# A change to a kernel

A Trainium2 kernel in Tile. Each change is traced through the code before it is run; then its result is given, and at the end why.

## The inputs

From the reference program:

~~~python
D_MODEL = 1024
BATCH = 1
SEQ = 512
DEPTH = 2
N_EVEN = (DEPTH + 1) // 2
N_ODD = DEPTH // 2
HEAD_DIM = 64
ATT_HEADS = D_MODEL // (2 * HEAD_DIM)
ATT_WIDTH = ATT_HEADS * HEAD_DIM
ROPE_DIM = HEAD_DIM // 4
ROPE_THETA = 500000.0
DILATED_BRANCHES = ((128, 1), (512, 4), (2048, 16))
ATT_BLOCK = 128
NEG_INF = -1e30
SSM_WIDTH = D_MODEL - ATT_WIDTH
SSM_GROUP = 16
SSM_GROUPS = SSM_WIDTH // SSM_GROUP
SSM_STATE = 64
EVEN_IN = 3 * ATT_WIDTH + SSM_WIDTH
LRU_WIDTH = D_MODEL
LRU_BLOCKS = 4
LRU_BLOCK_DIM = LRU_WIDTH // LRU_BLOCKS
CONV_WIDTH = 4
RG_C = 8.0
FFN_HIDDEN = -(-8 * D_MODEL // (3 * 256)) * 256
NORM_EPS = 1e-6
kernel_name = 'hybrid_dilated_attn_s5_rglru_block'
~~~

The reference program's inputs, by name, type and shape:

~~~text
x: float32 [1, 512, 1024]
positions: int32 [1, 512]
norm_mix_pre: float32 [2, 1024]
norm_mix_post: float32 [2, 1024]
norm_ffn_pre: float32 [2, 1024]
norm_ffn_post: float32 [2, 1024]
ev_w_in: float32 [1, 1024, 2048]
ev_w_out: float32 [1, 1024, 1024]
s5_a_re: float32 [1, 32, 64]
s5_a_im: float32 [1, 32, 64]
s5_log_dt: float32 [1, 32]
s5_b_re: float32 [1, 32, 64, 16]
s5_b_im: float32 [1, 32, 64, 16]
s5_c_re: float32 [1, 32, 16, 64]
s5_c_im: float32 [1, 32, 16, 64]
s5_d: float32 [1, 32, 16]
s5_w_glu: float32 [1, 512, 512]
od_w_in: float32 [1, 1024, 2048]
od_w_out: float32 [1, 1024, 1024]
rg_conv_w: float32 [1, 4, 1024]
rg_conv_b: float32 [1, 1024]
rg_w_r: float32 [1, 4, 256, 256]
rg_b_r: float32 [1, 1024]
rg_w_i: float32 [1, 4, 256, 256]
rg_b_i: float32 [1, 1024]
rg_lam: float32 [1, 1024]
ffn_w_gate: float32 [2, 1024, 2816]
ffn_w_up: float32 [2, 1024, 2816]
ffn_w_down: float32 [2, 2816, 1024]
~~~

## The kernel

This version passes the check below. Parts that the changes do not touch are left out, as marked.

~~~python
import heapq
import math
from contextlib import ExitStack
import numpy as np
import concourse.bass as bass
import concourse.tile as tile
from concourse import mybir
from concourse._compat import with_exitstack
F32 = mybir.dt.float32
F32R = mybir.dt.float32r
I32 = mybir.dt.int32
AF = mybir.ActivationFunctionType
ALU = mybir.AluOpType
PSUM = bass.MemoryType.PSUM
DRAM = bass.MemoryType.DRAM
P = 128
S = 512
D = 1024
NF = D // P
NT = S // P
HID = 2816
NH = HID // P
HEADS = 8
HD = 64
RH = 8
EPS = 1e-6
SG = 32
SP = 64
CH = 16
TC = 8
NK = S // TC
MAGIC = 12582912.0
S5_FIRST = 8000.0
S5_STEP = 9000.0
EV_TAIL = 4
EXTRA = 10
NORM_CS = (1400.0, 3000.0)
NORM_BC = (1500.0, 3000.0)
NORM_F = 1000.0
NDVE = 1
AT_D = 2
GLU_G = 11
GLU_P = 15
TURN = (12000.0, 12000.0)
# ... lines 45 to 48 left out
XSQ = 0
LOAD_B = 0.0
GELU_A = 0.7978845608028654
GELU_B = 0.044715
def _split_const(v, bits):
    m, e = math.frexp(v)
    return math.ldexp(math.floor(math.ldexp(m, bits)), e - bits)
TWO_PI = 2.0 * math.pi
# ... lines 57 to 59 left out
PI_F = float(np.nextafter(np.float32(math.pi), np.float32(0)))
C_ID = 0
C_BIAS = C_ID + P
C_JR = C_BIAS + 512
C_FREQ = C_JR + 9
C_EYE16 = C_FREQ + RH
C_N = C_EYE16 + CH
# ... lines 67 to 89 left out
):
    nc = tc.nc
    dve, act, pool = nc.vector, nc.scalar, nc.gpsimd
    sb = ctx.enter_context(tc.tile_pool(name="sb", bufs=1))
    psum = ctx.enter_context(tc.tile_pool(name="psum", bufs=1, space=PSUM))
    dr = ctx.enter_context(tc.tile_pool(name="dr", bufs=1, space=DRAM))
    def dump(name, ap):
        if dbg is not None and name in dbg:
            nc.sync.dma_start(dbg[name], ap)
    sets = {}
    def share(**kw):
        for k, v in kw.items():
            sets[k] = list(v)
    def bank(name, use="main"):
        q = sets[use]
        q.append(q.pop(0))
        return psum.tile([P, 512], F32, tag=f"bank{q[-1]}", name=name)
    def side(name):
        return bank(name, "side")
# ... lines 109 to 112 left out
    def start(gen, delay=0.0):
        heapq.heappush(steps, (clock[0] + delay, seq[0], gen))
        seq[0] += 1
    def step_one():
        due, _, gen = heapq.heappop(steps)
        clock[0] = max(clock[0], due)
        try:
            start(gen, next(gen))
        except StopIteration:
            pass
    def tick():
        while steps and steps[0][0] <= clock[0]:
            step_one()
    def drain():
        while steps:
            step_one()
    in_order = [False]
    pe_order = [False]
    ready = set()
    def seq_of(ins):
        if in_order[0]:
            tc.keep_in_program_order(ins)
    class Products:
        def matmul(self, o, lhsT, rhs, start, stop, **kw):
            self.pin(nc.tensor.matmul(o, lhsT=lhsT, rhs=rhs, start=start, stop=stop, **kw))
            n = 1
            for s in rhs.shape[1:]:
                n *= s
            clock[0] += max(n, 128) * 4 / 2.4 if rhs.dtype == F32 else n / 2.4
        def pin(self, ins):
            if in_order[0] or pe_order[0]:
                tc.keep_in_program_order(ins)
        def transpose(self, o, i, ident):
            self.pin(nc.tensor.transpose(o, i, ident))
            clock[0] += P * 2 / 2.4
    pe = Products()
    HT = S // 2
    HS = [slice(0, HT), slice(HT, S)]
    places = [(sb, f"w{i}") for i in range(22)]
    retired = set()
    def place(nm, dtype, base=None):
        p = next(p for p in places if base is None or p[0] is base)
        places.remove(p)
        return p[0].tile([P, S], dtype, tag=p[1], name=nm), p
    def give(ps):
        places.extend(p for p in ps if p not in retired)
    def shaped(t, n):
        return t.rearrange("p (k n) -> p k n", n=n)
    class Raw:
        def __init__(self, nk, n, nm, src=None, base=None):
            self.n, self.step = n, S // n
            self.parts, self.places = [], []
            for i in range(0, nk, self.step):
                t, p = place(f"wraw_{nm}_{i}", F32, base)
                self.parts.append(shaped(t, n))
                self.places.append(p)
                if src is not None:
                    nc.sync.dma_start(self.parts[-1], src[:, i:i + self.step])
        def free(self):
            give(self.places)
    class Chunk:
        def __init__(self, raw, nm, alloc=None, view=None, base=None, eng=None):
            n, self.step = raw.n, raw.step
            eng = eng or dve
            self.places, self.parts = [], []
            for i, src in enumerate(raw.parts):
                pair = []
                for q in ("hi", "lo"):
                    if alloc is not None:
                        t = alloc(f"w{q}_{nm}_{i}")
                    else:
                        t, p = place(f"w{q}_{nm}_{i}", F32R, base)
                        self.places.append(p)
# ... lines 186 to 188 left out
                if view is None:
                    act.activation(hi, src, AF.Copy)
                    eng.tensor_tensor(lo, src, hi.bitcast(F32), op=ALU.subtract)
                else:
                    for j in range(self.step):
                        r = src[:, j].rearrange("p (q g c) -> p q g c", g=8, c=CH)
# ... lines 195 to 197 left out
        def __call__(self, k):
            hi, lo = self.parts[k // self.step]
            return hi[:, k % self.step], lo[:, k % self.step]
        def free(self):
            give(self.places)
    def wchunk(src, nk, n, nm, **kw):
        return Chunk(Raw(nk, n, nm, src), nm, **kw)
    def wcols(w, c0, nk, nm, **kw):
        return wchunk(w[:, c0:c0 + P].rearrange("(k p) n -> p k n", p=P), nk, P, nm, **kw)
    def wrows(w, k0, nk, c0, nm, **kw):
        return wchunk(w[k0 * P:(k0 + nk) * P, c0:c0 + 512].rearrange("(k p) n -> p k n", p=P), nk, 512, nm, **kw)
    def wrows_cg(w, k0, nk, c0, nm, **kw):
        raw = Raw(nk, 512, nm)
        for k in range(nk):
            nc.sync.dma_start(raw.parts[k][:, 0], w[(k0 + k) * P:(k0 + k + 1) * P, c0:c0 + 512].rearrange(
                "(g c) n -> c g n", c=CH))
        return Chunk(raw, nm, **kw)
    def mm3(o, a, bhi, blo, first, last, **kw):
        ahi, alo = a
        pe.matmul(o, lhsT=ahi, rhs=bhi, start=first, stop=False, **kw)
        pe.matmul(o, lhsT=ahi, rhs=blo, start=False, stop=False, **kw)
        pe.matmul(o, lhsT=alo, rhs=bhi, start=False, stop=last, **kw)
        tick()
    cst = sb.tile([P, C_N], F32, name="cst")
    nc.sync.dma_start(cst[:, 0:P], consts[:, 0:P])
    tab_cm = tc.tile_pool(name="s5tab", bufs=1)
    tabp = tab_cm.__enter__()
    first_cm = tc.tile_pool(name="first", bufs=1)
    fp = first_cm.__enter__()
    xtok = [fp.tile([P, D], F32, name=f"xtok{t}") for t in range(NT)]
    vecs = [fp.tile([SP, P], F32, name=f"vec{i}") for i in range(2)]
    def load_x(t, h):
        s = slice(h * 512, h * 512 + 512)
        nc.sync.dma_start(xtok[t][:, s], x[0, t * P:(t + 1) * P, s])
    vcol = {}
    def load_vecs(i, lst):
        row = 0
        for nm, ap in lst:
            f = ap.flatten_outer_dims() if len(ap.shape) > 2 else ap
            n = int(np.prod(ap.shape)) // P
            pool.dma_start(vecs[i][row:row + n, :], f.rearrange("a (b c) -> (a b) c", c=P))
            vcol[nm] = i * SP + row
            row += n
        assert row == SP
    def s5_first():
        rows = fp.tile([SG, 4, SP], F32, name="s5rows")
        dt = fp.tile([P, SG], F32, name="s5dt0")
        nc.scalar.dma_start(dt, s5_log_dt.partition_broadcast(P))
        for i in range(2):
            nc.scalar.dma_start(rows[:, i, :], s5_a_re[0])
            nc.scalar.dma_start(rows[:, 2 + i, :], s5_a_im[0])
        nc.scalar.dma_start(cst[:, C_JR:], consts[:, C_JR:])
        s5_raw.update(rows=rows, dt=dt)
    def s5_loads():
        drow = fp.tile([SG, CH], F32, name="s5drow")
        nc.sync.dma_start(drow, s5_d[0])
        cc = [fp.tile([P, 4, 2, SP], F32, name=f"s5cc{i}") for i in range(2)]
        for i, src in enumerate((s5_c_re, s5_c_im)):
            for h in range(2):
                nc.sync.dma_start(cc[i][:, :, h, :], src[0].rearrange("(t g) c p -> (g c) t p", t=4))
        s5_raw.update(drow=drow, cc=cc)
# ... lines 259 to 272 left out
    posi = sb.tile([NT, P], I32, name="posi")
    nc.sync.dma_start(posi, positions.rearrange("o (t p) -> (o t) p", p=P))
    ident = cst[:, C_ID:C_ID + P]
    ones = sb.tile([P, P], F32, name="ones")
    dve.memset(ones, 1.0)
    neghalf = sb.tile([P, NT], F32, name="neghalf")
    dve.memset(neghalf, -0.5)
    halfpi = sb.tile([P, 1], F32, name="halfpi")
    dve.memset(halfpi, math.pi / 2)
    magic = sb.tile([P, 2], F32, name="magic")
    dve.memset(magic[:, 0:1], MAGIC)
    dve.memset(magic[:, 1:2], -MAGIC)
    sgn = sb.tile([P, 1], F32, name="sgn")
    dve.memset(sgn[0:SP], 1.0)
    dve.memset(sgn[SP:P], -1.0)
    cols = sb.tile([P, P], F32, name="cols")
    def turn_vecs(i, a=0, n=SP):
        b = bank(f"vps{i}{a}", "turned")
        pe.transpose(b[:, 0:n], vecs[i][0:n], ident[0:n, 0:n])
        dve.tensor_copy(cols[:, i * SP + a:i * SP + n], b[:, a:n])
    def col(nm, i):
        r = vcol[nm] + i
        return cols[:, r:r + 1]
    turn_vecs(0, 0, NF)
    def rstd_of(ssum, n, nm, mark=lambda ins: None, eps=None, keep=None):
        t = sb.tile([P, n], F32, tag="rs_t", bufs=2, name=f"rst_{nm}")
        y = sb.tile([P, n], F32, tag="rs_y", bufs=2, name=f"rsy_{nm}")
        if eps is None:
            mark(dve.tensor_scalar(t, ssum, 1.0 / D, EPS, op0=ALU.mult, op1=ALU.add))
        else:
            mark(dve.scalar_tensor_tensor(t, ssum, 1.0 / D, eps, op0=ALU.mult, op1=ALU.add))
        mark(pool.tensor_tensor(y, t, neghalf[:, 0:n], op=ALU.pow))
        if keep is not None:
            dve.tensor_scalar(keep, t, EPS, None, op0=ALU.mult)
        return y
    def col_sums(srcs, t0, n, nm, use="side"):
        b = bank(f"cs_{nm}", use)
        for t in range(n):
            ss = srcs(t0 + t)
            for i, s in enumerate(ss):
                pe.matmul(b[:, t:t + 1], lhsT=s, rhs=ones[:, 0:1], start=(i == 0), stop=(i == len(ss) - 1))
        return b[:, 0:n]
    def bcast_row(r, n, nm, use="side"):
        b = bank(f"bc_{nm}", use)
        for t in range(n):
            pe.matmul(b[:, t * P:(t + 1) * P], lhsT=r[:, t:t + 1].to_broadcast([P, P]), rhs=ident, start=True, stop=True)
        return b[:, 0:n * P]
    def bcast_sb(r, nm, use="side"):
        b = bcast_row(r, NT, nm, use)
        o = sb.tile([P, S], F32, tag="bcast", bufs=1, name=f"bcs_{nm}")
        act.activation(o, b, AF.Copy)
        return o
    xT = [sb.tile([P, S], F32, tag="xT", bufs=NF, name=f"xT_{f}") for f in range(NF)]
    def xg_tiles(nm):
        return ([sb.tile([P, S], F32R, tag="xh", bufs=NF, name=f"xh_{nm}{f}") for f in range(NF)],
                [sb.tile([P, S], F32R, tag="xl", bufs=NF, name=f"xl_{nm}{f}") for f in range(NF)])
    def out_proj(wget, ks, yh, yl, pname, layer, nm, otile, gname, glayer, ntail, tail_alloc, early, eng0=None,
# ... lines 330 to 332 left out
        acc = sb.tile([P, S], F32, tag="sqacc", bufs=2, name=f"oacc_{nm}")
# ... lines 334 to 342 left out
        for i in range(4):
            t = otile(i, f"o_{nm}{i}")
            dve.tensor_copy(t, banks[i])
            if i == 0:
                act.activation(acc, banks[i], AF.Square)
            else:
                q = sb.tile([P, S], F32, tag="sq", bufs=2, name=f"osq_{nm}{i}")
                act.activation(q, banks[i], AF.Square)
                dve.tensor_tensor(acc, acc, q, op=ALU.add)
            o.append(t)
# ... lines 353 to 371 left out
        share(next=(nb,))
        nsum = bank(f"ns_{nm}", "next")
        def next_sums(h, fs, q):
            for i, f in enumerate(fs):
                for t in range(2):
                    c = 2 * h + t
                    pe.pin(nc.tensor.matmul(nsum[:, c:c + 1], lhsT=q[:, i * HT + t * P:i * HT + (t + 1) * P],
                                            rhs=ones[:, 0:1], start=(c == 0 and f == 0), stop=(f == NF - 1),
                                            skip_group_check=True))
        def norm_half(h):
            def srcs(t):
                return [acc[:, t * P:(t + 1) * P], acc2[h][:, t % 2 * P:(t % 2 + 1) * P]]
            yield NORM_CS[h]
            cs = col_sums(srcs, 2 * h, 2, f"{nm}{h}")
            r = rstd_of(cs, 2, f"{nm}{h}", seq_of, None if eps is None else eps[:, 2 * h:2 * h + 2])
            yield NORM_BC[h]
            row = bcast_row(r, 2, f"{nm}{h}")
            late = []
            def split_lo():
                f = late.pop(0)
                seq_of(dve.scalar_tensor_tensor(xl[f][:, HS[h]], xT[f][:, HS[h]], col(gname, glayer * NF + f),
                                                xh[f][:, HS[h]].bitcast(F32), op0=ALU.mult, op1=ALU.subtract))
            for f in range(NF):
                oh, xf = o[f][:, HS[h]], xT[f][:, HS[h]]
                seq_of(dve.scalar_tensor_tensor(oh, oh, col(pname, layer * NF + f), row, op0=ALU.mult, op1=ALU.mult))
                if late and late[0] < max(NDVE, f - 1):
                    split_lo()
                if f < NDVE:
                    seq_of(dve.tensor_tensor(xf, xf, oh, op=ALU.add))
                else:
                    pool.tensor_tensor(xf, xf, oh, op=ALU.add)
                seq_of(act.activation(xh[f][:, HS[h]], xf, AF.Copy, scale=col(gname, glayer * NF + f)))
                if f % 2 == 0:
                    q = sb.tile([P, S], F32, tag="sqacc" if h else "sq", bufs=2, name=f"nsq_{nm}{h}{f}")
                seq_of(act.activation(q[:, HS[f % 2]], xf, AF.Square))
                late.append(f)
                if f % 2 and f > 1:
                    next_sums(h, (f - 3, f - 2), qlast)
                if f % 2:
                    qlast = q
                ready.update((h, q) for q in range(late[0]))
                yield NORM_F
            next_sums(h, (NF - 2, NF - 1), qlast)
            while late:
                split_lo()
            ready.update((h, q) for q in range(NF))
        in_order[0] = True
        for h in range(2):
            for i in range(4):
                b = bank(f"op_{nm}2{h}{i}")[:, 0:HT]
                for j in range(ntail):
                    k = ks[n - ntail + j]
# ... lines 424 to 426 left out
                q = sb.tile([P, HT], F32, tag="sqh", bufs=2, name=f"oqs_{nm}{h}{i}")
                seq_of(dve.tensor_tensor(oh, oh, b, op=ALU.add))
                seq_of(act.activation(q, oh, AF.Square))
                if i < 3:
                    seq_of(dve.tensor_tensor(acc[:, HS[h]], acc[:, HS[h]], q, op=ALU.add))
            acc2[h] = q
            start(norm_half(h))
# ... lines 434 to 438 left out
        sets["main"].insert(0, nb)
        return xh, xl, (first, bs), nsum
    def rows_of(w):
        return lambda k, c0, nm, **kw: wrows(w, k, 2, c0, nm, **kw)
    def x_split(src, h, l, g):
        act.activation(h, src, AF.Copy, scale=g)
        return dve.scalar_tensor_tensor(l, src, g, h.bitcast(F32), op0=ALU.mult, op1=ALU.subtract)
    NFIRST = 4
    def first_cols(lst, nm, eng=None):
        return [wcols(w, c0, NF, f"{nm}{i}", base=sb, eng=eng) for i, (w, c0) in enumerate(lst[:NFIRST])]
    def half_cols(h, ws, xh, xl, bs, nm):
        if bs is None:
            bs = [bank(f"{nm}b{i}") for i in range(NFIRST)]
        for k in range(NF):
            while (h, k) not in ready:
                step_one()
            for i in range(NFIRST):
                for j, w in enumerate(ws[i](k)):
                    pe.matmul(bs[i][:, HS[h]], lhsT=w, rhs=xh[k][:, HS[h]], start=(k + j == 0), stop=False)
                tick()
# ... lines 459 to 477 left out
    def run(gen, mid):
        next(gen)
        mid()
        for _ in gen:
            pass
    def ffn_cols(layer):
        return [(w[layer], n * P) for n in range(NH) for w in (ffn_w_gate, ffn_w_up)]
    def ffn_up(layer, xh, xl, first, nsum, nm, hp):
# ... lines 486 to 488 left out
        HK = NF // 2
        eps = sb.tile([P, NT], F32, tag="eps", bufs=1, name=f"eps_{nm}")
        def mid():
            env["rb"] = bcast_sb(rstd_of(nsum[:, 0:NT], NT, nm, keep=eps), nm, "mid")
        def gated(gt, ut, n):
            act.activation(gt, gt, AF.Silu)
            h = hp.tile([P, S], F32, tag=f"hh{n}", name=f"hh_{nm}{n}")
            dve.tensor_tensor(h, ut, gt, op=ALU.mult)
            hidden.append(h)
        def out_tiles(n):
            return (sb.tile([P, S], F32, tag="gt", bufs=2, name=f"gt_{nm}{n}"),
                    sb.tile([P, S], F32, tag="ut", bufs=2, name=f"ut_{nm}{n}"))
        def evac(i, b):
            n = i // 2
            if i % 2 == 0:
                env[n] = out_tiles(n)
                dve.tensor_tensor(env[n][0], b, env["rb"], op=ALU.mult)
            else:
                act.activation(env[n][1], b, AF.Copy)
                gated(*env[n], n)
# ... lines 509 to 511 left out
        def pair_weights(n, alloc=None, base=None):
            r0, r1 = [Raw(NF, P, f"{nm}{n}{i}", cols2[2 * n + i][0][:, n * P:(n + 1) * P].rearrange(
                "(k p) n -> p k n", p=P), base=base) for i in range(2)]
            (a11, a12), (a21, a22) = r0.parts, r1.parts
            rs = Raw(NF, P, f"s_{nm}{n}", base=base)
            rt = Raw(HK, P, f"t_{nm}{n}")
            (s1, s4), (s2,) = rs.parts, rt.parts
            dve.tensor_tensor(s1, a21, a22, op=ALU.add)
            dve.tensor_tensor(s2, s1, a11, op=ALU.subtract)
            dve.tensor_tensor(a21, a11, a21, op=ALU.subtract)
            dve.tensor_tensor(s4, a12, s2, op=ALU.subtract)
            return [Chunk(t, f"{nm}{n}{q}", alloc=alloc) for t, q in ((r0, "a"), (rs, "c"), (r1, "d"), (rt, "b"))]
# ... lines 524 to 526 left out
        wa, wc, wd, wb = pair_weights(
            NFIRST // 2, lambda name: hp.tile([P, S], F32R, tag=f"hh{next(own)}", name=name), sb)
        t1 = [(xh[k][:, HS[1]], xl[k][:, HS[1]]) for k in range(HK)]
        th, tl = [], []
        for k in range(HK):
            a = hp.tile([P, S], F32, tag=f"hh{7 + k % 2}", name=f"xa_{nm}{k}")
            b = hp.tile([P, S], F32, tag=f"hh{9 + k % 2}", name=f"xb_{nm}{k}")
            act.activation(a, xT[k], AF.Copy, scale=col("g1", layer * NF + k))
            act.activation(b, xT[k + HK], AF.Copy, scale=col("g1", layer * NF + k + HK))
            raw = Raw(4, HT, f"tr_{nm}{k}")
            (t2, t3), (t4, t0) = [(t[:, 0], t[:, 1]) for t in raw.parts]
            dve.tensor_tensor(t0, a[:, HS[1]], a[:, HS[0]], op=ALU.subtract)
# ... lines 539 to 541 left out
            h = hp.tile([P, 3, HT], F32R, tag="tq", bufs=8, name=f"th_{nm}{k}")
            l = hp.tile([P, 3, HT], F32R, tag="tq", bufs=8, name=f"tl_{nm}{k}")
# ... lines 544 to 552 left out
        X = {
# ... lines 554 to 557 left out
        }
        for i, q in enumerate(("t2", "t3", "t4")):
            X[q] = [(th[k][:, i], tl[k][:, i]) for k in range(HK)]
        def product(o, w2, k0, x, onto=False):
            for k in range(HK):
                mm3(o[:, HS[0]], w2(k0 + k), x[k][0], x[k][1], k == 0 and not onto, k == HK - 1, skip_group_check=onto)
        for n in range(NFIRST // 2, NH):
            if n > NFIRST // 2:
# ... lines 566 to 571 left out
            e = sb.tile([P, S], F32, tag="sq", bufs=2, name=f"pu_{nm}{n}")
            p5 = sb.tile([P, HT], F32, tag="sqh", bufs=2, name=f"pv_{nm}{n}")
# ... lines 574 to 579 left out
            act.activation(p5, b2[:, HS[0]], AF.Copy)
            product(b0, wa, HK, X["21"], onto=True)
            product(b1, wd, 0, X["t3"], onto=True)
            product(b2, wc, HK, X["22"], onto=True)
            product(b3, wd, HK, X["t4"])
            for w2 in (wa, wc, wd, wb):
# ... lines 586 to 597 left out
        for n in range(NH):
            if n < 4:
                h, _ = place(f"hi_{nm}{n}", F32R, hp)
            elif n < 16:
                h = sb.tile([P, S], F32R, tag="xh" if n < 12 else "xl", bufs=NF, name=f"hi_{nm}{n}")
            else:
                h = hp.tile([P, 3, HT], F32R, tag="tq", bufs=8, name=f"hi_{nm}{n}")
# ... lines 605 to 608 left out
            else:
                l = hp.tile([P, S], F32R, tag=f"hh{n - 1}", name=f"lo_{nm}{n}")
# ... lines 611 to 614 left out
    def spare(i, name):
        return sb.tile([P, S], F32, tag="gt" if i < 2 else "ut", bufs=2, name=name)
    def ffn(layer, xh, xl, first, nsum):
        with tc.tile_pool(name=f"hid{layer}", bufs=1) as hp:
            places[:0] = [(hp, f"w{i}") for i in range(EXTRA)]
            share(side=(6, 7))
            hh, hl, eps = ffn_up(layer, xh, xl, first, nsum, f"f{layer}", hp)
            def otile(i, name):
                if i < 4:
                    return spare(i, name)
                return hp.tile([P, S], F32, tag=f"hh{i - 1}", name=name)
            free = iter([21, 0, 1, 2, *range(7, 15)])
            def alloc(name):
                return hp.tile([P, S], F32R, tag=f"hh{next(free)}", name=name)
# ... lines 629 to 632 left out
    def ffn_last(xh, xl, first, nsum):
        hp = ctx.enter_context(tc.tile_pool(name="hid1", bufs=1))
        places[:0] = [(hp, f"w{i}") for i in range(EXTRA)]
        share(side=(6, 7))
        hh, hl, eps = ffn_up(1, xh, xl, first, nsum, "f1", hp)
        xk = [None] * (2 * NT)
        for h in range(2):
# ... lines 640 to 647 left out
        for h in range(2):
            nc.sync.dma_start(grow[h], norm_ffn_post[1:2, h * 512:(h + 1) * 512].partition_broadcast(P))
        banks = [[bank(f"fo{t}{h}") if 2 * t + h < 6 else side(f"fo{t}{h}") for h in range(2)] for t in range(NT)]
        def mm(t, h, k, w2):
            hi, lo = w2(h)
            tt = slice(t * P, t * P + P)
            o = banks[t][h]
            pe.matmul(o, lhsT=hh[k][:, tt], rhs=hi, start=(k == 0), stop=False)
            pe.matmul(o, lhsT=hh[k][:, tt], rhs=lo, start=False, stop=False)
            pe.matmul(o, lhsT=hl[k][:, tt], rhs=hi, start=False, stop=(k == NH - 1))
        def wdown(k):
            return wchunk(ffn_w_down[1][k * P:(k + 1) * P, :].rearrange("p (h n) -> p h n", n=S), 2, S, f"fo{k}")
# ... lines 660 to 667 left out
        for t in range(NT):
            ss = sb.tile([P, 2], F32, tag="ss", bufs=2, name=f"ss{t}")
            s0 = sb.tile([P, 1], F32, tag="s0", bufs=2, name=f"s0{t}")
            r = sb.tile([P, 1], F32, tag="rs_y", bufs=2, name=f"rsy_fin{t}")
            ys = []
            for h in range(2):
                for j in range(ntail):
                    mm(t, h, NH - ntail + j, tw[j])
                q = sb.tile([P, S], F32, tag="sq", bufs=2, name=f"fsq{t}{h}")
                act.activation(q, banks[t][h], AF.Square, accum_out=ss[:, h:h + 1])
                if h == 0:
                    pool.tensor_scalar(s0, ss[:, 0:1], 1.0 / D, eps[:, t:t + 1], op0=ALU.mult, op1=ALU.add)
                else:
                    pool.tensor_scalar(r, ss[:, 1:2], 1.0 / D, None, op0=ALU.mult)
                    pool.tensor_tensor(r, r, s0, op=ALU.add)
                    pool.tensor_tensor(r, r, neghalf[:, 0:1], op=ALU.pow)
                y = sb.tile([P, S], F32, tag="gt" if h else "ut", bufs=2, name=f"yo{t}{h}")
                dve.tensor_tensor(y, banks[t][h], grow[h], op=ALU.mult)
                ys.append(y)
            for h, y in enumerate(ys):
                dve.scalar_tensor_tensor(y, y, r, xk[2 * t + h], op0=ALU.mult, op1=ALU.add)
                nc.sync.dma_start(out[0, t * P:(t + 1) * P, h * 512:(h + 1) * 512], y)
    def wrap(pl, a, n, nm, eng=None):
        eng = eng or dve
        k = pl.tile([P, n], F32, tag=f"wr{n}{'' if eng is dve else 'p'}", bufs=1, name=f"wr_{nm}")
# ... lines 693 to 697 left out
        else:
            t = pl.tile([P, n], F32, tag=f"wt{n}", bufs=1, name=f"wt_{nm}")
# ... lines 700 to 703 left out
    def sincos(pl, a, n, nm, sscale=1.0):
        s = pl.tile([P, n], F32, name=f"sin_{nm}")
        c = pl.tile([P, n], F32, name=f"cos_{nm}")
        act.activation(s, a, AF.Sin, scale=sscale)
        dve.scalar_tensor_tensor(a, a, -1.0, a, op0=ALU.mult, op1=ALU.max)
        act.activation(c, a, AF.Sin, scale=-1.0, bias=halfpi)
        return s, c
    def exp_exact(pl, a, n, nm):
        t = pl.tile([P, n], F32, name=f"ex_t_{nm}")
        k = pl.tile([P, n], F32, name=f"ex_k_{nm}")
        e = pl.tile([P, n], F32, name=f"ex_e_{nm}")
# ... lines 715 to 726 left out
    GP = 4
    def s5_turn_a():
        rows = s5_raw["rows"]
        b = bank("s5pps", "turned")
        pe.transpose(b[:, 0:SG], rows[:, 0:2, :].rearrange("g a p -> g (a p)"), ident[0:SG, 0:SG])
        pe.transpose(b[:, SG:2 * SG], rows[:, 2:4, :].rearrange("g a p -> g (a p)"), ident[0:SG, 0:SG])
        ar = fp.tile([P, SG], F32, name="s5ar")
        dve.tensor_copy(ar, b[:, 0:SG])
        ai = fp.tile([P, SG], F32, name="s5ai")
        dve.tensor_copy(ai, b[:, SG:2 * SG])
        s5_raw.update(ar=ar, ai=ai)
    def s5_turn(lp):
        drow = s5_raw["drow"]
        b = bank("s5dps", "turned")
        d2 = fp.tile([SG, CH, 2], F32, name="s5drow2")
        dve.tensor_copy(d2, drow.unsqueeze(2).to_broadcast([SG, CH, 2]))
        for g in range(GP):
            pe.matmul(b[32 * g:32 * g + 32, 64:72], lhsT=d2.rearrange("g c a -> g (c a)"),
                      rhs=ident[0:SG, g:SG:GP], start=True, stop=True)
        d = lp.tile([P, SG // GP], F32, name="s5d")
        dve.tensor_copy(d, b[:, 64:72])
        T = {"d": d}
        bt = [lp.tile([P, SG, CH], F32, tag=f"s5b{i}", name=f"s5b{i}") for i in range(2)]
        T["b"] = bt
        cT = [lp.tile([P, SG, CH], F32, name=f"s5cT{i}") for i in range(2)]
# ... lines 752 to 758 left out
    def s5_params(lp, T):
        with tc.tile_pool(name="s5t", bufs=1) as tp:
            ar, ai, dt = s5_raw["ar"], s5_raw["ai"], s5_raw["dt"]
            edt, _, _ = exp_exact(tp, dt, SG, "dt")
            lam = tp.tile([P, SG], F32, name="s5lam")
            dve.tensor_tensor(lam, ar, edt, op=ALU.mult)
            th = tp.tile([P, SG], F32, name="s5th")
# ... lines 766 to 768 left out
            def outer(o, c, r, n, eng=None):
                (eng or dve).tensor_tensor(o.rearrange("p (g j) -> p g j", j=n), c.unsqueeze(2).to_broadcast([P, SG, n]),
                                  r.unsqueeze(1).to_broadcast([P, SG, n]), op=ALU.mult)
            la = tp.tile([P, SG * 9], F32, name="s5la")
            outer(la, lam, jr, 9)
            mag, mp, ms = exp_exact(tp, la, SG * 9, "mag")
            ph = tp.tile([P, SG * 9], F32, name="s5ph")
            outer(ph, th, jr, 9)
            wrap(tp, ph, SG * 9, "ph")
            ph8 = tp.tile([P, SG], F32, name="s5ph8")
            dve.tensor_scalar(ph8, th, 8.0, None, op0=ALU.mult)
            wrap(tp, ph8, SG, "ph8")
            for nm, src in (("b", ph8), ("a", None)):
                pk = lp.tile([P, SG * 9], F32, name=f"s5pk{nm}")
# ... lines 783 to 789 left out
            sh = tp.tile([P, SG], F32, name="s5sh")
# ... lines 791 to 793 left out
            r8 = lp.tile([P, SG], F32, name="s5r8")
            dve.tensor_copy(r8, m3[:, :, 8])
            T["r8"] = r8
            em = tp.tile([P, SG], F32, name="s5em")
            s1 = ms.rearrange("p (g j) -> p g j", j=9)[:, :, 1]
            p1 = mp.rearrange("p (g j) -> p g j", j=9)[:, :, 1]
            nr = tp.tile([P, SG], F32, name="s5nr")
# ... lines 801 to 809 left out
            den = tp.tile([P, SG], F32, name="s5den")
            den2 = tp.tile([P, SG], F32, name="s5den2")
# ... lines 812 to 815 left out
            qr = tp.tile([P, SG], F32, name="s5qr")
            qi = tp.tile([P, SG], F32, name="s5qi")
            qt = tp.tile([P, SG], F32, name="s5qt")
# ... lines 819 to 827 left out
            a1 = lp.tile([P, SG, 9], F32, name="s5a1")
            a2 = lp.tile([P, SG, 9], F32, name="s5a2")
# ... lines 830 to 833 left out
            mr = tp.tile([P, SG, TC], F32, name="s5mr")
            mi = tp.tile([P, SG, TC], F32, name="s5mi")
            mt = tp.tile([P, SG, TC], F32, name="s5mt")
# ... lines 837 to 845 left out
            m1 = lp.tile([P, SG, TC], F32, name="s5m1")
            m2 = lp.tile([P, SG, TC], F32, name="s5m2")
# ... lines 848 to 854 left out
    def s5_in_table(lp, T, pc):
        gs = slice(pc * GP, pc * GP + GP)
        em = lp.tile([P, GP, CH, TC], F32, tag="s5em", bufs=3, name=f"s5em{pc}")
        tn = lp.tile([P, GP, CH, TC], F32, tag="s5tn", name=f"s5tn{pc}")
        def bb(i):
            return T["b"][i][:, gs].unsqueeze(3).to_broadcast([P, GP, CH, TC])
        def mb(n):
            return T[n][:, gs].unsqueeze(2).to_broadcast([P, GP, CH, TC])
        dve.tensor_tensor(em, bb(0), mb("m1"), op=ALU.mult)
        dve.tensor_tensor(tn, bb(1), mb("m2"), op=ALU.mult)
        dve.tensor_tensor(em, em, tn, op=ALU.add)
        return em
    def s5_out_table(lp, T, pc):
        gs = slice(pc * GP, pc * GP + GP)
        gm = lp.tile([P, GP, 9, CH], F32, tag="s5gm", bufs=3, name=f"s5gm{pc}")
        tm = lp.tile([P, GP, 9, CH], F32, tag="s5tm", name=f"s5tm{pc}")
        def cb(i):
            return T["c"][i][:, gs].unsqueeze(2).to_broadcast([P, GP, 9, CH])
        def ab(n):
            return T[n][:, gs].unsqueeze(3).to_broadcast([P, GP, 9, CH])
        dve.tensor_tensor(gm, cb(0), ab("a1"), op=ALU.mult)
        dve.tensor_tensor(tm, cb(1), ab("a2"), op=ALU.mult)
        dve.tensor_tensor(gm, gm, tm, op=ALU.add)
        return gm
    def s5_phases(lp, T, pc):
        gs = slice(pc * GP, pc * GP + GP)
        cs = lp.tile([P, W4], F32, tag="s5cs", bufs=2, name=f"s5cs{pc}")
        sn = lp.tile([P, W4], F32, tag="s5sn", bufs=2, name=f"s5sn{pc}")
# ... lines 883 to 892 left out
        rr = sb.tile([P, W4], F32, tag="sqh", bufs=2, name=f"s5rr{pc}")
# ... lines 894 to 897 left out
    def swapped(lp, src, nm):
        o = lp.tile([P, W4], F32, tag="s5sw", bufs=2, name=f"s5x{nm}")
        for h in range(2):
            nc.scalar.dma_start(o[h * SP:(h + 1) * SP], src[(1 - h) * SP:(2 - h) * SP])
        return o
    def s5_piece(lp, T, pc, ud, st):
        q, g0 = pc // 2, pc % 2 * GP
        if g0 == 0:
            u = lp.tile([P, 8, NK], F32, tag="s5u", bufs=3, name=f"s5u{q}")
            nc.sync.dma_start(u, ud.rearrange("(g c) (i k) -> (c i) g k", c=CH, i=TC))
            st["u", q] = u
            st["ys", q] = lp.tile([P, 8, NK], F32, tag="s5ys", bufs=2, name=f"s5ys{q}")
# ... lines 910 to 913 left out
        bw = lp.tile([P, GP, P], F32, tag="s5bw", bufs=1, name=f"s5bw{pc}")
# ... lines 915 to 921 left out
        for g in range(GP):
            pe.matmul(b[:, g * NK:(g + 1) * NK], lhsT=bw[:, g, :], rhs=u[:, g0 + g, :], start=True, stop=True)
        st["w"] += 1
        ws = lp.tile([P, W4], F32, tag="s5x1", bufs=2, name=f"s5ws{pc}")
        act.activation(ws, b[:, 0:W4], AF.Copy)
        wx = swapped(lp, ws, f"w{pc}")
        t = lp.tile([P, W4], F32, tag="s5x2", bufs=2, name=f"s5t{pc}")
# ... lines 929 to 931 left out
        gs = lp.tile([P, W4], F32, tag="s5x1", bufs=2, name=f"s5g{pc}")
        dve.tensor_tensor_scan(gs, rr, t, 0.0, op0=ALU.mult, op1=ALU.add)
        yield S5_Z
        zs = lp.tile([P, 15, CH], F32, tag="s5zs", bufs=2, name=f"s5zs{pc}")
        pool.memset(zs[:, 0:7], 0.0)
        b = bank(f"s5zps{pc}", "s5z")
        for g in range(GP):
            pe.matmul(b[32 * g:32 * g + 32, 0:P], lhsT=em[:, g].rearrange("p c i -> p (c i)")[:, 0:P:4],
                      rhs=gm[:, g, 0:TC, :].rearrange("p j c -> p (j c)"), start=True, stop=True)
        act.activation(zs[:, 7:].rearrange("p j c -> p (j c)"), b[:, 0:P], AF.Copy)
        dve.scalar_tensor_tensor(zs[:, 7], cst[:, C_EYE16:C_EYE16 + CH], T["d"][:, pc:pc + 1], zs[:, 7],
                                 op0=ALU.mult, op1=ALU.add)
        tt = lp.tile([P, GP, P], F32, tag="s5tt", bufs=2, name=f"s5tt{pc}")
        for g in range(GP):
            z1 = zs[32 * g:32 * g + 32:2].rearrange("e l c -> e (l c)")[:, 0:P]
            nc.sync.dma_start(tt[:, g, :], bass.AP(z1.tensor, z1.offset, [list(z1.ap)[0], [CH, TC], [1, P]]))
        gx = swapped(lp, gs, f"g{pc}")
        t = lp.tile([P, W4], F32, tag="s5x2", bufs=2, name=f"s5t2{pc}")
        dve.tensor_tensor(t, sn, gx, op=ALU.mult)
        dve.tensor_tensor(gs, cs, gs, op=ALU.mult)
        xs = lp.tile([P, GP, NK], F32, tag="s5xs", bufs=2, name=f"s5xs{pc}")
# ... lines 953 to 958 left out
        for g in range(GP):
            o = yb[:, g * NK:(g + 1) * NK]
            pe.matmul(o, lhsT=gm[:, g, 1:9, :].rearrange("p j c -> p (j c)"), rhs=xs[:, g, :],
                      start=True, stop=False)
            pe.matmul(o, lhsT=tt[:, g, :], rhs=u[:, g0 + g, :], start=False, stop=True)
        act.activation(ys[:, g0:g0 + GP].rearrange("p g k -> p (g k)"), yb[:, 0:W4], AF.Copy)
        if g0:
            yd = dr.tile([P, S], F32, name=f"yd{q}")
            nc.sync.dma_start(yd, ys.rearrange("p g k -> p (g k)"))
            y = sb.tile([P, S], F32, tag="sq" if q < 2 else "sqacc", bufs=2, name=f"s5yf{q}")
# ... lines 969 to 971 left out
    def even_layer():
# ... lines 973 to 977 left out
        for h in range(2):
            for f0 in range(0, NF, 2):
                b = side(f"xps{h}{f0}")
                for i in range(2):
                    for t in range(2):
                        o = i * HT + t * P
                        pe.transpose(b[:, o:o + P], xtok[2 * h + t][:, (f0 + i) * P:(f0 + i + 1) * P], ident)
                for i in range(2):
                    src = b[:, i * HT:(i + 1) * HT]
                    split = x_split(src, xh[f0 + i][:, HS[h]], xl[f0 + i][:, HS[h]], col("g0", f0 + i))
                    act.activation(xT[f0 + i][:, HS[h]], src, AF.Copy)
# ... lines 989 to 997 left out
            if h == 0:
                T = s5_turn(tabp)
# ... lines 1000 to 1002 left out
        ssum = sb.tile([P, NT], F32, name="ssum0")
        sx = sb.tile([P, NT], F32, name="sx0")
        for t in range(NT):
            for h, s in enumerate((ssum, sx)):
                j = sb.tile([P, S], F32, tag="sq", bufs=2, name=f"xsq{t}{h}")
                with tc.issue_after(x_first[t // 2]):
                    act.activation(j, xtok[t][:, h * 512:(h + 1) * 512], AF.Square, accum_out=s[:, t:t + 1])
        dve.tensor_tensor(ssum, ssum, sx, op=ALU.add)
        r1 = rstd_of(ssum, NT, "m0")
        rq = sb.tile([P, NT], F32, name="rq")
        dve.tensor_scalar(rq, r1, -0.125, None, op0=ALU.mult)
        r = sb.tile([P, NT], F32, name="r0")
# ... lines 1015 to 1017 left out
        for q in range(4):
            up = sb.tile([P, TC, NK], F32, tag="gt" if q < 2 else "ut", bufs=2, name=f"up{q}")
            dve.tensor_tensor(up.rearrange("p i k -> p k i")[:, :, ::-1], ub[q].rearrange("p (k i) -> p k i", i=TC),
                              rb.rearrange("p (k i) -> p k i", i=TC), op=ALU.mult)
            ud = dr.tile([P, S], F32, name=f"ud{q}")
# ... lines 1023 to 1026 left out
        with tc.tile_pool(name="even", bufs=1) as lp:
# ... lines 1028 to 1030 left out
    def even_body(w, xh, xl, r, rq, uds, T, lp):
        share(qkv=(4, 0, 1, 2, 3), s5z=(5,), s5w=(6,), s5y=(7,), turn=(2,))
        posf = sb.tile([P, HT], F32, tag="sqh", bufs=2, name="posf")[0:NT, 0:P]
# ... lines 1034 to 1036 left out
        posc = lp.tile([P, NT], F32, name="posc")
        dve.tensor_copy(posc, b[:, 0:NT])
        ang = lp.tile([P, NT * RH], F32, name="ang")
# ... lines 1040 to 1043 left out
        rsn = lp.tile([P, NT, 2, RH], F32, name="rsn")
# ... lines 1045 to 1047 left out
        def load_b():
            for i, src in enumerate((s5_b_re, s5_b_im)):
                for h in range(2):
                    nc.sync.dma_start(T["b"][i][h * SP:(h + 1) * SP], src[0].rearrange("g p c -> p g c"))
            yield 0
# ... lines 1053 to 1056 left out
        def qkv_gemm(s, at_k=lambda k: None):
# ... lines 1058 to 1072 left out
            for t in range(NT):
                of = lp.tile([P, S], F32, tag="av", bufs=4, name=f"v{t}") if s == 2 else spare(t, f"qk{s}{t}")
# ... lines 1075 to 1077 left out
                if s < 2:
# ... lines 1079 to 1081 left out
                    tm = lp.tile([P, HEADS, 2, RH], F32, tag="rp0", bufs=2, name=f"rp{s}{t}")
# ... lines 1083 to 1086 left out
        def turned(ts, s, out):
            yield TURN[s]
            for hp in range(4):
                b = bank(f"tr{s}{hp}", "turn")
                for t in range(NT):
                    pe.transpose(b[:, t * P:(t + 1) * P],
                                 ts[t][:, 2 * hp:2 * hp + 2, :].rearrange("p h d -> p (h d)"), ident)
                o = lp.tile([P, S], F32, tag="qkT", bufs=8, name=f"qkT{s}{hp}")
                act.activation(o, b, AF.Copy)
                out.append(o)
                yield 700.0
        yh, yl = [], []
        late = {}
        def attention(qb, hp, ls, obs):
            nk = (qb + 1) * P
            svs = []
            for e in range(2):
# ... lines 1104 to 1107 left out
                sv = sb.tile([P, S], F32, tag="xh", bufs=NF, name=f"asv{qb}{hp}{e}")
                mn = lp.tile([P, 1], F32, tag="amn", bufs=4, name=f"amn{qb}{hp}{e}")
# ... lines 1110 to 1116 left out
            for e in range(2):
# ... lines 1118 to 1120 left out
                pt = sb.tile([P, S], F32, tag="xl", bufs=NF, name=f"apT{qb}{hp}{e}")
# ... lines 1122 to 1134 left out
            rl = lp.tile([P, HEADS], F32, tag="arl", bufs=2, name=f"arl{qb}")
# ... lines 1136 to 1141 left out
            rs = sb.tile([P, S], F32, tag="xh", bufs=NF, name=f"ars{qb}")
            act.activation(rs, rb, AF.Copy)
            of = sb.tile([P, S], F32, tag="xh", bufs=NF, name=f"aot{qb}")
# ... lines 1145 to 1159 left out
        live, lss, obs = {}, {}, {}
        def scores(i):
            qb, hp = units[i]
            if qb not in lss:
                lss[qb] = lp.tile([P, HEADS], F32, tag="als", bufs=2, name=f"als{qb}")
            live[i] = attention(qb, hp, lss[qb], obs)
            next(live[i])
        def at_k(k):
            if k >= NF - AT_D:
                if k == NF - AT_D:
                    while len(kT) < 4 or st["w"] < 8:
                        step_one()
                    share(score=(1, 6))
                scores(k - NF + AT_D)
        vt = qkv_gemm(2, at_k)
        share(turn=(0, 4), att=(2,), glu=(3, 5, 7, 0))
        for f in range(4):
            yh.append(sb.tile([P, S], F32R, tag="xl", bufs=NF, name=f"yh{f}"))
            yl.append(sb.tile([P, S], F32R, tag="gt" if f < 2 else "ut", bufs=2, name=f"yl{f}"))
        gb, yf = [], []
        def glu():
# ... lines 1181 to 1183 left out
            for q in range(4):
                y = st["yf", q]
                t = lp.tile([P, S], F32, tag="s5tt", bufs=2, name=f"gel{q}")
# ... lines 1187 to 1233 left out
        for i in range(4):
            sg = lp.tile([P, S], F32, tag="s5tt", bufs=2, name=f"glsg{i}")
            with tc.issue_after(late["exp"]):
                act.activation(sg, gb[i], AF.Sigmoid)
            yo = lp.tile([P, S], F32, tag="s5em", bufs=3, name=f"glyo{i}")
            dve.scalar_tensor_tensor(yo.rearrange("p (k i) -> p i k", i=TC), yf[i].rearrange("p (i k) -> p i k", i=TC), 0.5,
                                     sg.rearrange("p (i k) -> p i k", i=TC), op0=ALU.mult, op1=ALU.mult)
            h = lp.tile([P, S], F32R, tag="qkT", bufs=8, name=f"yh{4 + i}")
            l = lp.tile([P, S], F32R, tag="qkT", bufs=8, name=f"yl{4 + i}")
# ... lines 1243 to 1246 left out
        def otile(i, name):
            if i < 4:
                return lp.tile([P, S], F32, tag="s5gm" if i < 3 else "s5bw", bufs=3 if i < 3 else 1, name=name)
            return lp.tile([P, S], F32, tag="av", bufs=4, name=name)
        def wget(k, c0, nm, **kw):
            return (wrows if k < 4 else wrows_cg)(ev_w_out[0], k, 2, c0, nm, **kw)
        dead = iter([(lp, t, b) for t, b in (("s5u", 3), ("s5u", 3), ("s5ys", 2), ("s5ys", 2))] + [(lp, t, 1) for t in ("s5tm", "s5tn")]
                    + [(tabp, t, 1) for t in ("s5b0", "s5b1")])
        def alloc(name):
            pl, tag, bufs = next(dead)
            return pl.tile([P, S], F32R, tag=tag, bufs=bufs, name=name)
        return out_proj(wget, list(range(NF)), yh, yl, "p0", 0, "mo0", otile, "g1", 0, EV_TAIL,
                        alloc, lambda: first_cols(ffn_cols(0), "f0"))
    def odd_cols():
        return [(od_w_in[0], f * P) for f in range(NF)]
    def odd_layer(xh, xl, first, nsum):
        with tc.tile_pool(name="odd", bufs=1) as lp:
            return odd_body(xh, xl, first, nsum, lp)
    def odd_body(xh, xl, first, nsum, lp):
        w = od_w_in[0]
        lam = cols[:, vcol["lam"]:vcol["lam"] + NF]
        la = lp.tile([P, NF], F32, name="la")
        dve.scalar_tensor_tensor(la, lam, -1.0, lam, op0=ALU.mult, op1=ALU.min)
        le, _, _ = exp_exact(lp, la, NF, "lam")
        l2 = lp.tile([P, NF], F32, name="l2")
# ... lines 1272 to 1275 left out
        lt = lp.tile([P, NF], F32, name="lt")
# ... lines 1277 to 1280 left out
        sp8 = lp.tile([P, NF], F32, name="sp8")
        nsp8 = lp.tile([P, NF], F32, name="nsp8")
# ... lines 1283 to 1288 left out
        def mid():
            env["rb"] = bcast_sb(rstd_of(nsum[:, 0:NT], NT, "m1"), "m1", "mid")
        def conv(f, b):
            xp = lp.tile([P, S + 3], F32, tag="xp", bufs=2, name=f"xp{f}")
            dve.memset(xp[:, 0:3], 0.0)
            dve.tensor_tensor(xp[:, 3:], b, env["rb"], op=ALU.mult)
            c = lp.tile([P, S], F32, tag="xc", bufs=NF, name=f"xc{f}")
# ... lines 1296 to 1298 left out
            h = lp.tile([P, S], F32R, tag="ch", bufs=NF, name=f"ch{f}")
            l = lp.tile([P, S], F32R, tag="cl", bufs=NF, name=f"cl{f}")
# ... lines 1301 to 1310 left out
        def gates(blk, after=None):
# ... lines 1312 to 1315 left out
            for n in range(2):
                f = blk * 2 + n
                for i, bn in enumerate(("br", "bi")):
# ... lines 1319 to 1322 left out
                    if i == 0:
                        t = lp.tile([P, S], F32, tag="gr", bufs=NF, name=f"gr{f}")
                        gr.append(t)
                    else:
                        t = lp.tile([P, S + 3], F32, tag="xp", bufs=2, name=f"gi{f}")[:, 0:S]
# ... lines 1328 to 1333 left out
        def recurrence(fs):
            with tc.issue_after(last["sig"]):
                for f in fs:
                    a = lp.tile([P, S], F32, tag="ga", bufs=NF, name=f"ga{f}")
                    act.activation(a, gr[f], AF.Exp, scale=nsp8[:, f:f + 1])
                    last["exp"] = act.activation(gr[f], gr[f], AF.Tanh, scale=sp8[:, f:f + 1]).ins
                    m = sb.tile([P, S], F32, tag="sq", bufs=2, name=f"lm{f}")
# ... lines 1341 to 1349 left out
        def gate_product(f):
            w2 = wcols(w, D + f * P, NF, f"gg{f}")
            b = bank(f"gg{f}")
            for k in range(NF):
                mm3(b, w2(k), xh[k], xl[k], k == 0, k == NF - 1)
            w2.free()
            g = sb.tile([P, S], F32, tag="gt" if f % 4 < 2 else "ut", bufs=2, name=f"gg{f}")
            dve.tensor_tensor(g, b, env["rb"], op=ALU.mult)
            return g
        def gated(f, g):
            with tc.issue_after(last["sqrt"]):
                act.activation(g, g, AF.Gelu_apprx_tanh)
            dve.tensor_tensor(g, g, xc[f], op=ALU.mult)
            h = lp.tile([P, S], F32R, tag="ch", bufs=NF, name=f"y1h{f}")
            l = lp.tile([P, S], F32R, tag="cl", bufs=NF, name=f"y1l{f}")
            act.activation(h, g, AF.Copy)
            dve.tensor_tensor(l, g, h.bitcast(F32), op=ALU.subtract)
            yh.append(h)
            yl.append(l)
# ... lines 1369 to 1381 left out
        def otile(i, name):
            if i < 4:
                return spare(i, name)
            return lp.tile([P, S], F32, tag="gr", bufs=NF, name=name)
        free = iter(["ga"] * 8 + ["xc"] * 4)
        def alloc(name):
            return lp.tile([P, S], F32R, tag=next(free), bufs=NF, name=name)
        return out_proj(rows_of(od_w_out[0]), list(range(NF)), yh, yl, "p0", 1, "mo1", otile, "g1", 1, 6,
                        alloc, lambda: first_cols(ffn_cols(1), "f1"))
    xh, xl, first, nsum = even_layer()
    for f in range(NF):
        dump(f"x1_{f}", xT[f])
    xh, xl, first, nsum = ffn(0, xh, xl, first, nsum)
# ... lines 1395 to 1398 left out
    xh, xl, first, nsum = odd_layer(xh, xl, first, nsum)
# ... lines 1400 to 1402 left out
_INS = ['x', 'positions', 'norm_mix_pre', 'norm_mix_post', 'norm_ffn_pre', 'norm_ffn_post',
# ... lines 1404 to 1406 left out
_OUTS = [((1, 512, 1024), 'float32')]
def kernel(**inputs):
# ... lines 1409 to 1415 left out
    for name, a in [(n, inputs[n]) for n in _INS] + [("consts", _constants())]:
        a = _np.ascontiguousarray(a)
        arrays[f"in_{name}_dram"] = a
        args.append(nc.dram_tensor(f"in_{name}_dram", a.shape, _mybir.dt.from_np(a.dtype), kind="ExternalInput").ap())
    for i, (shape, dtype) in enumerate(_OUTS):
        dt = _mybir.dt.from_np(_np.dtype(dtype))
        args.append(nc.dram_tensor(f"out_{i}_dram", shape, dt, kind="ExternalOutput").ap())
# ... lines 1423 to 1428 left out
~~~

## The check

Each version is built for the chip and then run in the instruction-level simulator with its race detector on. The run must end, and the outputs must be finite and agree with the reference within bounds. A version can fail by a data race, a semaphore race, a deadlock, NaN or inf, wrong values, a read of memory that it has not written, or a refusal by the build. The simulator fills memory that was never written with NaN and refuses most reads of bytes that still belong to an earlier tile. Tile gives a tile its slot at its first write; tiles of one tag take their slots in the order in which the code first writes them, while other ready work may be reordered; a deadlock over slots is found when the kernel is built.

## Change 1, to the kernel above

~~~diff
--- before.py
+++ after.py
@@ -371,13 +371,6 @@
         nb = sets["main"].pop(0)
         share(next=(nb,))
         nsum = bank(f"ns_{nm}", "next")
-        def next_sums(h, fs, q):
-            for i, f in enumerate(fs):
-                for t in range(2):
-                    c = 2 * h + t
-                    pe.pin(nc.tensor.matmul(nsum[:, c:c + 1], lhsT=q[:, i * HT + t * P:i * HT + (t + 1) * P],
-                                            rhs=ones[:, 0:1], start=(c == 0 and f == 0), stop=(f == NF - 1),
-                                            skip_group_check=True))
         def norm_half(h):
             def srcs(t):
                 return [acc[:, t * P:(t + 1) * P], acc2[h][:, t % 2 * P:(t % 2 + 1) * P]]
@@ -387,6 +380,8 @@
             yield NORM_BC[h]
             row = bcast_row(r, 2, f"{nm}{h}")
             late = []
+            sq = [sb.tile([P, S], F32, tag="sqacc" if h else "sq", bufs=2, name=f"nsq_{nm}{h}{i}") for i in range(2)]
+            sq = [q[:, HS[i]] for q in sq for i in range(2)]
             def split_lo():
                 f = late.pop(0)
                 seq_of(dve.scalar_tensor_tensor(xl[f][:, HS[h]], xT[f][:, HS[h]], col(gname, glayer * NF + f),
@@ -401,17 +396,17 @@
                 else:
                     pool.tensor_tensor(xf, xf, oh, op=ALU.add)
                 seq_of(act.activation(xh[f][:, HS[h]], xf, AF.Copy, scale=col(gname, glayer * NF + f)))
-                if f % 2 == 0:
-                    q = sb.tile([P, S], F32, tag="sqacc" if h else "sq", bufs=2, name=f"nsq_{nm}{h}{f}")
-                seq_of(act.activation(q[:, HS[f % 2]], xf, AF.Square))
+                seq_of(act.activation(sq[f % 3] if f else sq[3], xf, AF.Square))
+                if f > 1:
+                    seq_of(dve.tensor_tensor(sq[3], sq[3], sq[(f - 1) % 3], op=ALU.add))
                 late.append(f)
-                if f % 2 and f > 1:
-                    next_sums(h, (f - 3, f - 2), qlast)
-                if f % 2:
-                    qlast = q
                 ready.update((h, q) for q in range(late[0]))
                 yield NORM_F
-            next_sums(h, (NF - 2, NF - 1), qlast)
+            seq_of(dve.tensor_tensor(sq[3], sq[3], sq[(NF - 1) % 3], op=ALU.add))
+            for t in range(2):
+                c = 2 * h + t
+                pe.pin(nc.tensor.matmul(nsum[:, c:c + 1], lhsT=sq[3][:, t * P:(t + 1) * P], rhs=ones[:, 0:1],
+                                        start=True, stop=True))
             while late:
                 split_lo()
             ready.update((h, q) for q in range(NF))
~~~

### Trace

1. The diff, hunk by hunk.
- Hunk 1 deletes `next_sums`, the helper that accumulated eight features into `nsum[:, c:c+1]`, with one `start` for the whole bank.
- Hunk 2 creates two [128, 512] F32 tiles per `norm_half` (tag "sq" for h=0, "sqacc" for h=1, bufs=2) and cuts them into four 256-column halves.
- Hunk 3 changes the Square destination to `sq[f % 3] if f else sq[3]` and adds a pinned vector add into `sq[3]` for f > 1. It drops `qlast` and the per-pair sums. After the loop come one more add and two matmuls with `start=True, stop=True` into columns 2h and 2h+1 of `nsum`.

2. The slices. `[q[:, HS[i]] for q in sq for i in range(2)]` evaluates the outer iterable first, on the old list. With tiles A and B the result is sq[0]=A[0:256], sq[1]=A[256:512], sq[2]=B[0:256], sq[3]=B[256:512]. Four disjoint halves of [128, 256], the shape of `xf`. The later generator `(h, q) for q in ...` has its own `q`. The parameter `h` is in scope.

3. Is every feature counted exactly once?
- f=0: Square to sq[3].
- f=1: Square to sq[1], no add.
- f=2: Square to sq[2]; the add takes sq[1%3=1], feature 1.
- f=3: Square to sq[0]; the add takes sq[2], feature 2.
- f=4: Square to sq[1]; the add takes sq[0], feature 3.
- f=5: Square to sq[2]; the add takes sq[1], feature 4.
- f=6: Square to sq[0]; the add takes sq[2], feature 5.
- f=7: Square to sq[1]; the add takes sq[0], feature 6.
- Afterwards: the add takes sq[7%3=1], feature 7.

All eight are summed once, and each slice has a Square before its first read. sq[3] gets feature 0 before the first add reads it.

4. Does a Square overwrite a value before it is added? sq[1] holds feature 1 and is rewritten at f=4, while its reader is the add at f=2. sq[2] (feature 2) is read at f=3 and rewritten at f=5. sq[0] (feature 3) is read at f=4 and rewritten at f=6. In general the reader stands at f+1 and the rewrite at f+3. The write after read crosses ScalarE and VectorE, and Tile derives a semaphore from the access history of these tiles. The source is generated in the right order, so that dependency points the right way.

5. Are consecutive adds on VectorE ordered? The add at f=3 reads sq[3] written by the add at f=2. The Trainium skill's VectorE page warns that the DRAIN does not make a same-engine read after write safe. Here both operands are tracked Tile accesses, and Tile supplies the semaphores, so the chain is ordered by wait as well as by pin. Output and in0 are the identical range, and both inputs start at partition 0, so there is no quadrant difference. The operands are F32 in SBUF, legal for `tensor_tensor`.

6. Do the pins close a cycle? For a middle trip, f=4: VectorE has the product on `oh`, perhaps `split_lo`, then the add of feature 3. ScalarE has the copy to `xh[4]`, then Square 4. The add needs Square 3, earlier on ScalarE. Square 4 needs `xf` (Pool add, from VectorE's earlier `oh`) and the release of sq[1] by the add at f=2, earlier on VectorE. Each edge points to something emitted before. The last add needs Square 7. The two matmuls need that add, and nothing on VectorE before it needs them. No cycle.

7. Slots. The first write is B at f=0, then A at f=1, reverse of creation. Is that a trouble? Slots go at first write, and with bufs=2 both tiles fit once the previous holders are gone. For h=0, tag "sq": the earlier users are `osq_` tiles, whose adds into `acc` precede. For h=1, tag "sqacc": `acc` holds one slot, and its last readers are the `col_sums` matmuls before `yield NORM_BC[h]`, all emitted before the first Square. The old kernel put four tiles through these two slots; now two stay live to the end. Would another tile of the tag be first written in that span? The h loop of `out_proj` uses "sqh". The printed part of `half_cols` allocates only banks. `pu_`, tag "sq", is written in the pair loop of `ffn_up`, and `lm` in `recurrence`; the printed `half_cols` steps the generators until (h, 7) is ready, which is set only at the end of `norm_half`. Parts of `out_proj` and `half_cols` are left out, so this closes on the printed lines only.

8. PSUM flags. Old: one `start` on (c=0, f=0) and clear bits elsewhere. New: each of four columns is a single matmul with `start=True`. By the Trainium skill's PSUM page, `first_mm` clears bits over the bank × quadrants but leaves the data, and no column is accumulated afterwards. With h=0 writing columns 0 and 1, the starts on columns 2 and 3 later remove only bits. Columns 0 to 3 all hold data when `rstd_of(nsum[:, 0:NT], ...)` reads them. `col_sums` also has several groups closed one after another in one bank. No group stays open in this bank, so the dropped `skip_group_check` has nothing to guard.

9. `nsum` is now first written at the end of `norm_half(0)`, formerly at f=3. Could another tile on bank `nb` get in first? `nb` is popped from "main" before `nsum` is made and returned only by `sets["main"].insert(0, nb)`. Main banks for `op_` in the h loop exclude it. `bs` is already a value at the return; its creation is in left-out lines. If it is made before `sets["main"].insert(0, nb)`, `bs` does not include `nb`. Later main banks come after the halves, and the completion of half 0 requires (0, 7), set after the new matmuls.

10. Matmul operands: lhsT is [128, 128] F32 from sq[3], t=0 taking columns 0–127 and t=1 columns 128–255; rhs is [128, 1] ones; out is [128, 1]. The result per token is the sum over 128 partitions of the eight-feature sum, which is the old sum over f and partitions. Only the fp32 rounding order differs. Token group c=2h+t matches `HS[h]`.

11. Leftover references: the printed code has no other call of `next_sums` or use of `qlast`; left-out lines cannot be checked. SBUF does not grow, as the tags, sizes and bufs already exist.

12. Weighing: no fault follows from the printed lines. The riskiest new access is the rotating Square into `sq[f % 3]` against the add that reads `sq[(f - 1) % 3]`; the add being emitted one trip later, two before the rewrite, closes it. The second risk is both slots being held longer, closed by `half_cols` waiting on `ready`. The forecast is that the version should pass.

Verdict before the run: it passes the check (chance of passing: 88 in 100).

### Result

The version passed the check. It also gave the right result on a Trainium2 chip.

## Why change 1 passed

A near version deadlocked:

~~~text
DeadlockException: Deadlock detected!
Tile wraw_f030_4_3717 (needed by I-3718, InstDMACopy from kernel.py::170) is waiting for a slot of tag 'w12' of pool 'sb' (bufs=1); all of that tag's slots are held by whi_f00_0_2942.
Tile wraw_f031_0_3719 (needed by I-3720, InstDMACopy from kernel.py::170) is waiting for a slot of tag 'w13' of pool 'sb' (bufs=1); all of that tag's slots are held by wlo_f00_0_2943.
Tile wraw_f031_4_3721 (needed by I-3722, InstDMACopy from kernel.py::170) is waiting for a slot of tag 'w18' of pool 'sb' (bufs=1); all of that tag's slots are held by whi_f00_1_2946.
[cut]
~~~

From that version to this one:

~~~diff
--- before.py
+++ after.py
@@ -381,6 +381,6 @@
             row = bcast_row(r, 2, f"{nm}{h}")
             late = []
-            sq = [sb.tile([P, S], F32, tag="sqacc" if h else "sq", bufs=2, name=f"nsq_{nm}{h}{i}")[:, HS[j]]
-                  for i in range(2) for j in range(2)]
+            sq = [sb.tile([P, S], F32, tag="sqacc" if h else "sq", bufs=2, name=f"nsq_{nm}{h}{i}") for i in range(2)]
+            sq = [q[:, HS[i]] for q in sq for i in range(2)]
             def split_lo():
                 f = late.pop(0)
~~~

The easiest break is the number of tiles `norm_half` keeps alive. Each call works with four half-width buffers, `sq[0]` to `sq[3]`, but tag "sq" or "sqacc" has `bufs=2`. This version calls `sb.tile` twice and slices each tile with `HS[0]` and `HS[1]`, so four buffers fit two slots.

The near version put `sb.tile(...)` inside the double loop, giving four tiles. `sq[3]` takes a slot at f=0 and `sq[1]` at f=1; `sq[2]` is first written at f=2. By then neither slot can be released: `sq[3]` is read by the final matmuls and `sq[1]` is used until feature 7. Those accesses come after the Square into `sq[2]`, so the wait is circular.

The printed part of the message does not name the sq tags. It shows `wraw_f030_4_3717` waiting for 'w12', held by `whi_f00_0_2942`. That is likely the downstream end: the first feed-forward weights are still needed by products that wait for normalised features, so `pair_weights` gets no slot. The only differing lines are the allocation, which ties the message to them. The slot rule is from the check's text; `bufs=2` is from the code.

Reusing a half is also sound: feature 1 enters `sq[1]` at f=1, is added at f=2, and the slice is rewritten at f=4.

The trace in hindsight. Steps 2 and 7 decide the case: two tiles cut into four halves, both fitting in a tag of two slots. Step 7 noted that two tiles "stay live to the end" but did not say that four separate tiles would block; the near version's run shows that. Recounting steps 3 and 4 gives each of the eight features added once, with the rewrite two trips after the add. Step 7 rested partly on left-out lines of `out_proj` and `half_cols`, and steps 9 and 11 on left-out lines too. The result settles those doubts about slots, bank order and leftover references for this build, and the right result on the chip supports steps 5 and 8.

To carry over. When a change keeps several partial buffers alive under one tag, count the `tile()` calls that a comprehension really makes against `bufs`, and check that, when a tile waits for a slot, some live tile of the tag has a last use that does not depend on the waiting tile's first write.
